# A change to a kernel

A Trainium2 kernel in raw Bass. Each change is traced through the code before it is run; then its result is given, and at the end why.

## The inputs

From the reference program:

~~~python
D_MODEL = 1024
BATCH = 1
SEQ = 256
DEPTH = 2
D_CONV = D_MODEL // 2
D_POOL = D_MODEL // 2
CONV_K = 31
POOL_WINDOWS = (2, 4, 8, 16)
N_POOL_GROUPS = len(POOL_WINDOWS)
POOL_GROUP = D_POOL // N_POOL_GROUPS
POOL_OUT_GROUP = D_MODEL // N_POOL_GROUPS
N_BRANCHES = 2
D_IN = 2 * D_CONV + D_POOL + N_BRANCHES * D_MODEL
N_EXPERT_GROUPS = 4
EXPERTS_PER_GROUP = 8
N_EXPERTS = N_EXPERT_GROUPS * EXPERTS_PER_GROUP
TOP_K = 2
D_EXPERT = D_MODEL // 4
N_MOD = 6
EPS = 1e-6
HEAD_DIM = 64
N_HEADS = D_MODEL // HEAD_DIM
SWA_Q_HEADS = N_HEADS // 2
SWA_KV_HEADS = max(1, SWA_Q_HEADS // 4)
MOBA_HEADS = N_HEADS - SWA_Q_HEADS
SWA_WIDTH = SWA_Q_HEADS * HEAD_DIM
SWA_KV_WIDTH = SWA_KV_HEADS * HEAD_DIM
MOBA_WIDTH = MOBA_HEADS * HEAD_DIM
MIX_WIDTH = SWA_WIDTH + MOBA_WIDTH
IN_COLS = SWA_WIDTH + 2 * SWA_KV_WIDTH + 3 * MOBA_WIDTH
SWA_WINDOW = 128
SWA_BLOCK = 128
MOBA_BLOCK = 256
MOBA_TOPK = 3
MOBA_Q_CHUNK = 128
T5_BUCKETS = 32
T5_MAX_DIST = 128
N_MOD_2 = 9
def setup_inputs(seed=0):
    out = dict(first_inputs(seed))
    for name, value in second_inputs(seed + 1).items():
        if name != "x":
            out[name + "_2"] = value
    return out
def setup_inputs(seed=0):
    import zlib
    import numpy as np
    out = dict(_drawn_inputs(seed))
    spreads = {}
    factors = {'conv_b': 4.547,
     'conv_ln_g': 3.743,
     'conv_ln_b': 7.085,
     'b_conv_out': 5.677,
     'b_router_group': 27.118,
     'b_router_expert': 6.597,
     'mix_b_in_2': 5.396,
     'attn_sinks_2': 4.4,
     'group_gain_2': 7.184,
     'ada_b_2': 2.836}
    for name, (base, spread) in spreads.items():
        noise = np.random.default_rng([zlib.crc32(name.encode()), seed]).standard_normal(out[name].shape)
        drawn = base * np.exp(spread * noise) if base else spread * noise
        out[name] = __import__('jax').numpy.asarray(drawn.astype(out[name].dtype))
    for name, factor in factors.items():
        out[name] = (out[name] * factor).astype(out[name].dtype)
    return out
~~~

## The kernel

This version passes the check below. Parts that the changes do not touch are left out, as marked.

~~~python
import itertools
import math
from contextlib import ExitStack
import numpy as np
import concourse.bass as bass
from concourse import mybir
F32 = mybir.dt.float32
F32R = mybir.dt.float32r
ALU = mybir.AluOpType
ACT = mybir.ActivationFunctionType
X = mybir.AxisListType.X
P = 128
T = 256
D = 1024
KD = D // P
TH = T // P
# ... lines 17 to 26 left out
GRP = 4
EPG = 8
# ... lines 29 to 42 left out
ARENA = 10560
WINDOWS_MAX = T // P
SLOTS = GRP * P
# ... lines 46 to 62 left out
HIGHS = 4
def up_piece(e, j):
    return j + (4 + 6 * (e - 1) if e else 0)
def down_piece(e, j):
    return j + (8 + 6 * e if e < NE - 1 else 4 + 6 * e)
PIECES_1 = down_piece(NE - 1, 2)
WIN_GROUPS = [[0, 2, 1], [3, 4, 5], [6, 7, 8], [9, 10, 11], [12, 13]]
ROWS_1 = dict(norm1=(0, 8), ada=(8, 48), conv_b=(56, 4), ln_g=(60, 4), ln_b=(64, 4), out_b=(68, 8),
              pool_s=(76, 8), norm2=(84, 8))
NR_1 = 92
ROWS_2 = dict(ada=(0, 72), pre=(72, 24), post=(96, 24))
# ... lines 74 to 84 stand in the diff
def build(nc, a, out, scratch):
    with ExitStack() as ctx:
        def sb(name, shape):
            return ctx.enter_context(nc.sbuf_tensor(name, shape, F32))
        def sem(name):
            return ctx.enter_context(nc.semaphore(name))
# ... lines 91 to 93 left out
        arena_at = nc.sbuf_base
        arena = sb("arena", [P, ARENA + 2 * KD * T])
# ... lines 96 to 98 left out
        silu_at = nc.sbuf_base - 4 * 4 * T
# ... lines 100 to 105 left out
        ones = sb("ones", [P, P])
# ... lines 107 to 118 left out
        rt = sb("rt", [P, 664])
        iota = sb("iota", [P, SLOTS])
        before = sb("before", [P, P])
        ahead = sb("ahead", [P, AHEAD * AC])
        cnext = sb("cnext", [P, KD])
        most = ctx.enter_context(nc.sbuf_tensor("most", [1, 1], mybir.dt.int32))
# ... lines 125 to 127 left out
        ps = ctx.enter_context(nc.psum_tensor("ps", [P, 8, 512], F32))
        wsp = nc.alloc_sbuf_tensor_at("wsp", [P, SPLITS, 2, PIECE], F32R, offset=arena_at)
        at = arena_at + 4 * SPLITS * 2 * PIECE
# ... lines 131 to 134 left out
        def carve(at, *shape):
            n = int(np.prod(shape))
            v = arena[:, at:at + n]
            if len(shape) == 2:
                v = v.rearrange("p (a b) -> p a b", a=shape[0])
            return v, at + n
        ga, at = carve(0, KD, T)
        gb, at = carve(at, KD, T)
        vpad, at = carve(at, KC, PAD + T)
        cv, at = carve(at, KC, T)
        sg, at = carve(at, KC, T)
        upad, at = carve(at, KC, UPAD + T)
        w1, at = carve(at, KC, UPAD + T)
        w2, at = carve(at, KC, UPAD + T)
        assert at <= ARENA
        hg, at = carve(0, WINDOWS_MAX, KD * SLOTS)
        hg = hg.rearrange("p w (k s) -> p w k s", k=KD)
        gsel, _ = carve(at, WINDOWS_MAX, TH * SLOTS)
        gsel = gsel.rearrange("p w (h s) -> p w h s", h=TH)
        yg, at = carve(at, WINDOWS_MAX, D)
        gselT, at = carve(at, WINDOWS_MAX, GRP * T)
        gselT = gselT.rearrange("p w (g t) -> p w g t", g=GRP)
        actT, at = carve(at, 2, WINDOWS_MAX * 2 * P)
# ... lines 158 to 163 stand in the diff
        at_act = at_gt + WINDOWS_MAX * GRP * T
        act_r = nc.alloc_sbuf_tensor_at("act_r", [P, 2, 2, 2 * P], F32R, offset=arena_at + 4 * at_act)
        free_at = [arena_at + 4 * v for v in (at_yg + D, at_gt + GRP * T, at_act + 8 * P)] + [silu_at + 4 * 2 * T]
        assert ARENA + KD * T <= at_act + 8 * P and at_act + 8 * P + PIECE <= ARENA + 2 * KD * T
        wsg = [nc.alloc_sbuf_tensor_at(f"wsg{i}", [P, PIECE], F32R, offset=v) for i, v in enumerate(free_at)]
        silu_1 = silu[:].rearrange("p a b t -> p (a b t)")[:, 0:2 * T].rearrange("p (a t) -> p a t", a=2)
        act_1 = act[:].rearrange("p a b t -> p (a b t)")[:, 2 * T:].rearrange("p (a t) -> p a t", a=2)
        ring_lo = nc.alloc_sbuf_tensor_at("ring_lo", [P, RING, BUF], F32R, offset=ring_at)
        qa, at = carve(0, 4, T)
        ka, at = carve(at, 1, T)
        va, at = carve(at, TH, P)
        qb, at = carve(at, 4, T)
        kb, at = carve(at, 4, T)
        vb, at = carve(at, TH, 2 * T)
        yT, at = carve(at, KD, T)
        sc, at = carve(at, 4, 384)
        pr, at = carve(at, 4, 384)
        pt, at = carve(at, 2, 384)
# ... lines 182 to 186 left out
        first_in, consts, init_t, init_v, bias_w, bias_r, bias_m, out_s, out_e, fin = (
            sem(n) for n in "first_in consts init_t init_v bias_w bias_r bias_m out_s out_e fin".split())
        arrived, all_in, layer_go = sem("arrived"), sem("all_in"), sem("layer_go")
        cleared = [sem(n) for n in NAMES] + [sem(n) for n in ("act_own", "dve_own", "pool_own", "pe_own")]
        S = Named(**{n: s for n, s in zip(NAMES, cleared)})
        act_own, dve_own, pool_own, pe_own = cleared[-4:]
        block = ctx.enter_context(nc.Block())
        class Own:
# ... lines 195 to 199 left out
            def wait(self):
                self.eng.wait_ge(self.s, self.n)
            def link(self, ins):
                self(ins)
                self.wait()
        def turn(blk, l, unit):
            return l * ((UNITS_1, UNITS_2)[blk] // RING) + (0, L * UNITS_1 // RING)[blk] + unit // RING
        def wait_landed(eng, blk, l, unit, extra=0, parts=(0, 1)):
            for part in parts:
                eng.wait_ge(landed[unit % RING][part], (turn(blk, l, unit) + extra + 1) * (32, 16)[part])
# ... lines 210 to 215 stand in the diff
            eng.drain().then_inc(arrived, 1)
            if clears:
                eng.wait_ge(arrived, (n + 1) * 4)
                eng.sem_inc(all_in, 1)
                first, last = cleared[0].num, cleared[-1].num
                assert last - first == len(cleared) - 1
                eng.sem_clear(range(first, last + 1))
# ... lines 223 to 247 left out
        def high_piece(slot, j, view=None):
            v = wsg[slot][:] if view is None else wsg[slot][:].bitcast(view)
            return v.rearrange("p (g k n) -> p g k n", g=2, k=2) if j < 4 else v
        def split_part(slot, part, n, view=None):
# ... lines 252 to 259 left out
        def _(sp):
            def acquire(blk, l, unit, extra=0, parts=(0, 1)):
                for part in parts:
                    sp.wait_ge(free[unit % RING][part], turn(blk, l, unit) + extra + 1)
            def send(unit, i, dst, src):
                sp.dma_start(dst, src).then_inc(landed[unit % RING][i // 2], 16)
# ... lines 266 to 335 left out
            def rows_2(l):
                lc = bass.ds(l, 1)
                def put(dst, src):
                    sp.dma_start(dst, src).then_inc(rows_in, 16)
# ... lines 340 to 452 left out
        def _(pe):
# ... lines 454 to 461 left out
            def sum_squares(n, parts=1, bank=2, order=range(KD)):
                for i, k in enumerate(order):
                    pe.wait_ge(S.sq, 8 * n + i + 1)
                    half = k * parts // KD
                    per = KD // parts
                    last = mm(ps[:, bank, half * T:half * T + T], ones[:], tA[:, k, :],
                              start=(i % per == 0), stop=(i % per == per - 1))
                last.then_inc(S.sum, 1)
# ... lines 470 to 512 left out
            def experts(l, nw):
                def up(e, j0, j1):
# ... lines 515 to 522 left out
                    for j in range(j0, j1):
# ... lines 524 to 526 left out
                        for k in (2 * j, 2 * j + 1):
                            if nw == 1:
# ... lines 529 to 531 left out
                                dst = ps[:, e % 2, :]
# ... lines 533 to 540 left out
                def turn_act(e):
# ... lines 542 to 546 left out
                    for w in range(nw):
                        src = act_1[:, e % 2, :] if nw == 1 else act[:, e % 2, w, :]
# ... lines 549 to 552 left out
                def down_slots(e):
# ... lines 554 to 559 left out
                    first, final = e % EPG == 0, e % EPG == EPG - 1
                    for c in range(2):
                        p = down_piece(e, c)
                        if nw == 1:
                            pe.wait_ge(S.wlo, p + 1)
                            hi, lo = (act_r[:, e % 2, part, c * P:(c + 1) * P] for part in range(2))
                            for n in range(2):
                                cols = slice(n * 512, (n + 1) * 512)
                                w_hi, w_lo = high_piece(p % HIGHS, 4)[:, cols], low_piece(unit, 4 + c)[:, cols]
                                dst = ps[:, 4 + n, :]
# ... lines 570 to 579 left out
                def scatter(g):
                    pe.wait_ge(S.yg, g + 1)
                    for p in range(4):
                        if 4 * g + p >= 2:
                            pe.wait_ge(S.xs, 4 * g + p - 1)
                        bank = 6 + p % 2 if nw == 1 else 3 - p % 2
# ... lines 586 to 590 left out
                        last.then_inc(S.sc_t, 1)
# ... lines 592 to 628 left out
            with pe.Fori(0, L) as l:
# ... lines 630 to 704 left out
                for j in range(4):
# ... lines 706 to 709 left out
                        last = project(ps[:, j, c * T:(c + 1) * T],
                                       lambda k: w3(unit)[:, j % 3, k, c * P:(c + 1) * P], lambda k: ga[:, k, :])
                    last.then_inc(S.o_t, 1)
                    if j >= 2:
                        pe.wait_ge(S.o_t, j + 1)
# ... lines 715 to 731 stand in the diff
                        at = hf * D + k * P
                        last = pe.transpose(ps[:, at // 512, at % 512:at % 512 + P], h[:, k, hf * P:(hf + 1) * P],
                                            ident[:])
                        if k % 4 == 3:
# ... lines 736 to 762 stand in the diff
                        for g in range(GRP):
                            for hf in range(TH):
                                at = w * NE + g * EPG
                                last = mm(ps[:, 4, at:at + EPG], gsel[:, w, hf, g * P:(g + 1) * P],
# ... lines 767 to 774 stand in the diff
                before_moe = own.n
                with pe.If(fullest > P):
                    gather(2)
                    experts(l, 2)
                after_moe, own.n = own.n, before_moe
                with pe.Else():
                    gather(1)
                    experts(l, 1)
# ... lines 783 to 786 left out
            with pe.Fori(0, L) as l:
# ... lines 788 to 790 left out
                for f in range(2):
# ... lines 792 to 795 left out
                    def dn(e, at, count, done, first=False, final=False):
                        pe.wait_ge(S.act, done)
                        down(at, count, (base + e) % 2, first, final)
                    if f:
                        pe.wait_ge(S.prod, base)
                    gate_up(0, pb, KD * f)
                    pe.wait_ge(S.prod, base + 1)
                    gate_up(4, pb + 4)
                    dn(0, 8, pb + 8, base + 1, first=True)
                    with pe.Fori(0, 2) as i:
                        for j in range(4):
                            pe.wait_ge(S.prod, i * 4 + base + j + 2)
# ... lines 808 to 812 left out
                    pe.wait_ge(S.prod, base + 10)
# ... lines 814 to 831 left out
                    m0, m1, m2 = MIX_2
# ... lines 833 to 853 left out
                    wait_landed(pe, 1, l, m1)
# ... lines 855 to 861 left out
                    wait_landed(pe, 1, l, m2)
                    evicted(S.vv, 1)
                    pair(2, m2, 0, 0)
                    for hf in range(TH):
                        evicted(S.qk, 4 + hf)
                        project(ps[:, 3 * (1 - hf), :], lambda k: h[:, k, hf * P:(hf + 1) * P],
                                lambda k: w3(m2)[:, 1:3, k, :]).then_inc(S.mm, 1)
# ... lines 869 to 880 left out
                    for i in range(NH + 3):
                        if i < NH:
                            q, k, _ = head(i)
                            if i >= 2:
                                pe.wait_ge(S.sc, i - 1)
# ... lines 886 to 888 left out
                        if 0 <= t < NH:
# ... lines 890 to 892 left out
                            if t >= 2:
                                pe.wait_ge(S.pt, t - 1)
# ... lines 895 to 899 left out
                        if t >= 0:
                            _, _, v = head(t)
                            pe.wait_ge(S.pt, t + 1)
# ... lines 903 to 905 left out
                            bank = t // 2 % 2
                            mm(ps[r:r + HD, bank, 0:T], v(0), pt[:, t % 2, 0:T], start=True, stop=False)
                            mm(ps[r:r + HD, bank, P:T], v(1), pt[:, t % 2, T:384], start=False, stop=True
                               ).then_inc(S.pv, 1)
                    sum_squares(3, 2)
                    for k in range(KD):
                        pe.wait_ge(S.yn, k + 1)
# ... lines 913 to 931 left out
        def _(eng):
            own = Own(eng, act_own)
            act_ = nc.scalar.activation
            def square(k, src):
                act_(tA[:, k, :], src, ACT.Square).then_inc(S.sq, 1)
            def squares(src, ready=None, first=0):
                for k in range(KD):
                    if ready is not None:
                        eng.wait_ge(ready, first + k)
                    square(k, src(k))
            def squares_added(n):
                for k in X_ORDER:
                    if k < POOL_ADDS:
                        eng.wait_ge(S.xp, POOL_ADDS * n + k + 1)
                    else:
                        eng.wait_ge(S.xd, (KD - POOL_ADDS) * n + k - POOL_ADDS + 1)
# ... lines 948 to 965 left out
            def high(at, count, l, unit, n, extra=0):
                if n in (0, 4):
                    wait_landed(eng, 1, l, unit, extra, (n // 4,))
                if not isinstance(count, int) or count >= SPLITS:
                    eng.wait_ge(S.wused, count - SPLITS + 1)
                act_(split_part(at % SPLITS, 0, n), piece(unit, n), ACT.Identity).then_inc(S.whi, 1)
            def gate_silu(slot, count):
                eng.wait_ge(S.wused, count)
                act_(silu[:, slot, :, :], ps[:, 0:2, 0:T], ACT.Silu).then_inc(S.sil, 1)
            def high_act(slot, count, pieces=None):
                eng.wait_ge(S.prod, count)
                if pieces is not None:
                    eng.wait_ge(S.wused, pieces)
                act_(asp[:, slot, 0], silu[:, slot, :, :], ACT.Identity).then_inc(S.ph, 1)
            def gather(nw):
                for w in range(nw):
                    eng.wait_ge(S.gt_t, w + 1)
                    for j in range(2):
# ... lines 984 to 993 stand in the diff
                        act_(silu_1[:, e % 2, :], ps[:, e % 2, 0:256], ACT.Silu).then_inc(S.sil, 1)
                        return
                    for w in range(nw):
                        last = act_(silu[:, e % 2, w, :], ps[:, w, 0:256], ACT.Silu)
                    last.then_inc(S.sil, 1)
                def high_parts(n0, n1):
                    for n in range(n0, min(n1, PIECES_1) if nw == 1 else n0):
                        e, j = piece_of(n)
                        if j in (0, 4):
                            wait_landed(eng, 0, l, EXPERT_1[e], parts=(j // 4,))
                        if n >= HIGHS:
                            eng.wait_ge(S.wused, n - HIGHS + 1)
                        act_(high_piece(n % HIGHS, j), piece(EXPERT_1[e], j), ACT.Identity).then_inc(S.whi, 1)
                def results(e):
                    eng.wait_ge(S.wused, down_piece(e, 1) + 1)
                    for w in range(nw):
# ... lines 1010 to 1016 stand in the diff
                    high_parts(done, done + 2)
                    if e and e % EPG == 0:
                        results(e - 1)
                    high_parts(done + 2, up_piece(e + 1, 1) + HIGHS)
                    eng.wait_ge(S.at_t, e + 1)
                    if nw == 1:
                        act_(act_r[:, e % 2, 0, :], ps[:, 2, 0:2 * P], ACT.Identity).then_inc(S.at, 1)
                    else:
                        act_(actT[:, e % 2, 0:nw], ps[:, 2, 0:nw * 256].rearrange("p (w c n) -> p w c n", w=nw, c=2),
                             ACT.Identity).then_inc(S.at, 1)
                    high_parts(max(done + 2, up_piece(e + 1, 1) + HIGHS), up_piece(e + 1, 3) + HIGHS)
                results(NE - 1)
            eng.wait_ge(init_t, 1)
            act_(cvec[:], ps[:, 4, 0:16], ACT.Silu).then_inc(init_v, 1)
            eng.wait_ge(init_v, 1)
            act_(fvec[:], ps[:, 4, 16:24], ACT.Identity).then_inc(init_v, 1)
# ... lines 1033 to 1035 left out
            with eng.Fori(0, L) as l:
# ... lines 1037 to 1045 left out
                for pair in range(2):
                    eng.wait_ge(S.proj, 5 + pair)
                    eng.wait_ge(S.upad, 1)
                    act_(upad[:, 2 * pair:2 * pair + 2, UPAD:], ps[:, pair, :].rearrange("p (c t) -> p c t", c=2),
                         ACT.Identity).then_inc(S.ev, 1)
                for i in range(6, 14):
# ... lines 1052 to 1055 left out
                    if i == 11:
                        for c in range(KC):
                            eng.wait_ge(S.lnc, c + 1)
                            act_(sg[:, c, :], cv[:, c, :], ACT.Square).then_inc(S.lnq, 1)
# ... lines 1060 to 1072 left out
                root(1, bank=6)
                table(ACT.Exp)
                shift(1, 24, 6)
                for j in range(4):
                    eng.wait_ge(S.ht_t, j + 1)
                    act_(tA.rearrange("p k t -> p (k t)")[:, j * 512:(j + 1) * 512], ps[:, j, :], ACT.Identity
# ... lines 1079 to 1084 stand in the diff
                eng.wait_ge(S.route, 1)
                fullest = eng.value_load(most[0:1, 0:1], min_val=0, max_val=T)
                before_moe = own.n
                with eng.If(fullest > P):
                    gather(2)
# ... lines 1090 to 1095 stand in the diff
                boundary(eng, own, l + 1)
            table(ACT.Sqrt)
            squares(xk)
            root(0)
            boundary(eng, own, L + 1)
            with eng.Fori(0, L) as l:
# ... lines 1102 to 1104 left out
                for f in range(2):
# ... lines 1106 to 1152 left out
                    for k in range(KD):
                        if k % 2 == 0 and k < 6:
                            eng.wait_ge(S.dn, 3 * f + k // 2 + 1)
                        elif k == 6:
                            eng.wait_ge(S.wused, pb + PIECES_FF)
# ... lines 1158 to 1167 left out
                    for n, (dst, c0, bank, name) in enumerate(tiles):
                        eng.wait_ge(S.mm, n + 1)
                        cs = range(1 if name == "k" else 2)
# ... lines 1171 to 1173 left out
                        last.then_inc(S.qk, 1)
                    eng.wait_ge(small[1], (l + 1) * (16 * SMALL_2))
                    for i in range(NH + 3):
                        if i < NH:
                            st = stat[:, i % 4, :]
                            eng.wait_ge(S.nm, i + 1)
# ... lines 1180 to 1189 left out
                        if 0 <= t < NH:
                            eng.wait_ge(S.T, t + 1)
                            if t >= 2:
                                eng.wait_ge(S.pv, t - 1)
                            act_(pt[:, t % 2, :], ps[:, 6 + t % 2, 0:384], ACT.Identity).then_inc(S.pt, 1)
                        t = i - 3
                        if t >= 0 and t % 2:
                            eng.wait_ge(S.pv, t + 1)
                            act_(yT[:, t // 2, :], ps[:, t // 2 % 2, 0:T], ACT.Identity).then_inc(S.y, 1)
# ... lines 1199 to 1211 left out
        def _(eng):
# ... lines 1213 to 1238 left out
            def keep_ahead(n, bank):
                eng.wait_ge(S.ada_sum, n)
                v_.tensor_copy(ahead[:], ps[:, bank, 0:AHEAD * AC]).then_inc(S.ada_mod, 1)
# ... lines 1242 to 1246 left out
            def normalize(n, k0=0, k1=KD):
                if k0 == 0:
                    own.wait()
# ... lines 1250 to 1253 left out
            def low(at, count, unit, n):
                eng.wait_ge(S.whi, count + 1)
                v_.tensor_tensor(split_part(at % SPLITS, 1, n), piece(unit, n), split_part(at % SPLITS, 0, n, F32),
                                 ALU.subtract).then_inc(S.wlo, 1)
                if n in (3, 5):
                    eng.wait_ge(S.wlo, count + 1)
                    release(eng, unit, (n // 4,))
            def product(slot, count):
                eng.wait_ge(S.sil, count)
                v_.tensor_tensor(silu[:, slot, :, :], silu[:, slot, :, :], ps[:, 0:2, T:2 * T], ALU.mult
                                 ).then_inc(S.prod, 1)
            def low_act(slot, count):
                eng.wait_ge(S.ph, count)
                v_.tensor_tensor(asp[:, slot, 1], silu[:, slot, :, :], asp[:, slot, 0].bitcast(F32), ALU.subtract
                                 ).then_inc(S.act, 1)
            def low_tokens(p, at, n, k0, k1):
                for k in range(k0, k1):
                    eng.wait_ge(S.h, KD * n + k + 1)
                    v_.scalar_tensor_tensor(hsp[:, 1, k, :], h[:, k, :], mod[:, at + k:at + k + 1],
                                            hsp[:, 0, k, :].bitcast(F32), ALU.add, ALU.subtract
                                            ).then_inc(S.hl, 1)
            def copy_vectors(n_a, n_b):
# ... lines 1276 to 1278 left out
                own.wait()
            v_.memset(ones[:], 1.0).then_inc(consts, 1)
            v_.memset(eps[:], EPS).then_inc(consts, 1)
            eng.wait_ge(init_t, 2)
            v_.tensor_tensor(ga.rearrange("p k t -> p (k t)")[0:NH, 0:384], ps[0:NH, 5, 0:384],
                             gb.rearrange("p k t -> p (k t)")[0:NH, 0:384], ALU.add).then_inc(bias_w, 1)
# ... lines 1285 to 1301 left out
            with eng.Fori(0, L) as l:
# ... lines 1303 to 1325 left out
                def conv(c):
                    own(v_.tensor_scalar(cv[:, c, :], vpad[:, c, 0:T], vB[:, c:c + 1],
                                         row(vA, ROWS_1, "conv_b", c), ALU.mult, ALU.add))
                    for j in range(1, TAPS):
                        own.wait()
# ... lines 1331 to 1353 left out
                for c in range(KC):
                    v_.tensor_tensor(cv[:, c, :], cv[:, c, :], rstd[:, 0:T], ALU.mult).then_inc(S.lnz, 1)
# ... lines 1356 to 1371 left out
                ahead1(1)
                for j in range(KD):
                    eng.wait_ge(S.o_t, j // 2 + 1)
                    v_.scalar_tensor_tensor(x[:, j, :], ps[:, j // 2, j % 2 * T:j % 2 * T + T],
                                            mod[:, 16 + j:17 + j], x[:, j, :], ALU.mult, ALU.add
# ... lines 1377 to 1386 stand in the diff
                d2, e2 = rt[:, 88:90], rt[:, 90:92]
                gmax, gsum, gmin = rt[:, 92:94], rt[:, 94:96], rt[:, 96:98]
                m1, c1, m2, c2 = (rt[:, 98 + 2 * i:100 + 2 * i] for i in range(4))
                wa, wb = rt[:, 106:108], rt[:, 108:110]
                og = rt[:, 112:120].rearrange("p (h n) -> p h n", h=TH)
                o1, o2, tin, cand = (rt[:, 120 + 16 * i:136 + 16 * i].rearrange("p (h n) -> p h n", h=TH)
                                     for i in range(4))
                cm8 = rt[:, 184:200].rearrange("p (h n) -> p h n", h=TH)
                cg = rt[:, 200:208].rearrange("p (h n) -> p h n", h=TH)
                sel = rt[:, 208:272].rearrange("p (h g e) -> p h g e", h=TH, g=GRP)
                rank = rt[:, 272:280].rearrange("p (h n) -> p h n", h=TH)
                slot = rt[:, 280:280 + 2 * WINDOWS_MAX].rearrange("p (w h) -> p w h", h=TH)
# ... lines 1399 to 1401 left out
                def first_of(dst, values, top, c, tmp, n):
                    own.link(v_.tensor_tensor(tmp, values, wide(top, n), ALU.is_equal))
                    for hf in range(TH):
                        own(v_.scalar_tensor_tensor(tmp[:, hf, :], tmp[:, hf, :], -64.0, iota[:, 0:n],
                                                    ALU.mult, ALU.add))
                    own.wait()
                    own.link(v_.tensor_reduce(c, tmp, X, ALU.min))
                    for hf in range(TH):
                        own(v_.tensor_scalar(tmp[:, hf, :], tmp[:, hf, :], c[:, hf:hf + 1], None, ALU.is_equal))
                    own.wait()
                    own.link(v_.tensor_copy(dst, tmp))
                eng.wait_ge(S.log_t, 1)
                for hf in range(TH):
                    own(v_.tensor_tensor(lg[:, hf, :], ps[:, 4, hf * NL:(hf + 1) * NL], rb[:], ALU.add))
                own.wait()
                own.link(v_.tensor_reduce(gmax, lg[:, :, 0:GRP], X, ALU.max))
                v_.tensor_tensor(dg.rearrange("p (h n) -> p h n", h=TH), lg[:, :, 0:GRP], wide(gmax, GRP),
                                 ALU.subtract).then_inc(S.log, 1)
                first_of(og, lg[:, :, 0:GRP], gmax, gmin, cg, GRP)
                eng.sem_inc(S.sel, 1)
                for hf in range(TH):
# ... lines 1423 to 1432 stand in the diff
                own.link(v_.scalar_tensor_tensor(r2, r2, float(P), r1, ALU.mult, ALU.add))
                for w in range(WINDOWS_MAX):
                    own.link(v_.tensor_scalar(slot[:, w, :], r1, float(P), -8192.0 if w == 0 else 8192.0,
# ... lines 1436 to 1451 stand in the diff
                own.link(v_.scalar_tensor_tensor(wa, e2, 1.0, gsum, ALU.add, ALU.mult))
                own.link(v_.reciprocal(wa, wa))
                own.link(v_.tensor_tensor(wb, wa, e2, ALU.mult))
                for hf in range(TH):
                    own.link(v_.tensor_scalar(cm8[:, hf, :], o1[:, hf, :], wa[:, hf:hf + 1], None, ALU.mult))
                    last = v_.scalar_tensor_tensor(cm8[:, hf, :], o2[:, hf, :], wb[:, hf:hf + 1], cm8[:, hf, :],
                                                   ALU.mult, ALU.add)
                    if hf == 0:
                        own(last)
                last.then_inc(S.cs_t, 1)
                def experts(nw):
                    def low_parts(n0, n1):
                        for n in range(n0, min(n1, PIECES_1) if nw == 1 else n0):
                            e, j = piece_of(n)
                            eng.wait_ge(S.whi, n + 1)
# ... lines 1467 to 1476 stand in the diff
                            eng.wait_ge(S.at_t, e - 1)
                        for w in range(nw):
                            to = act_1[:, e % 2, :] if nw == 1 else act[:, e % 2, w, :]
                            gate = silu_1[:, e % 2, :] if nw == 1 else silu[:, e % 2, w, :]
                            last = v_.scalar_tensor_tensor(to, gate, cslot[:, w, e:e + 1],
                                                           ps[:, e % 2 if nw == 1 else w, 256:512],
                                                           ALU.mult, ALU.mult)
                        last.then_inc(S.act, 1)
                    def low_turned(e):
                        eng.wait_ge(S.at, e + 1)
                        v_.tensor_tensor(act_r[:, e % 2, 1, :], ps[:, 2, 0:2 * P], act_r[:, e % 2, 0, :].bitcast(F32),
                                         ALU.subtract).then_inc(S.atl, 1)
                    def add_group(g):
                        for p in range(4):
                            eng.wait_ge(S.sc_t, 4 * g + p + 1)
                            if g:
                                eng.wait_ge(S.xs, 4 * g + p - 3)
                            bank = 6 + p % 2 if nw == 1 else 3 - p % 2
                            for c in range(2):
                                k = 2 * p + c
                                last = v_.scalar_tensor_tensor(x[:, k, :], ps[:, bank, c * T:(c + 1) * T],
                                                               mod[:, 40 + k:41 + k], x[:, k, :],
                                                               ALU.mult, ALU.add)
                                if c == 0:
                                    own(last)
# ... lines 1502 to 1508 stand in the diff
                        if nw == 2 and added is not None:
                            add_group(added)
                        low_parts(up_piece(e, 3) + HIGHS, up_piece(e + 1, 0) + HIGHS)
                        if nw == 1:
                            if added is not None:
                                add_group(added)
                            low_parts(max(up_piece(e, 3), up_piece(e + 1, 0)) + HIGHS, up_piece(e + 1, 1) + HIGHS)
# ... lines 1516 to 1521 stand in the diff
                    experts(2)
                after_moe, own.n = own.n, before_moe
                with eng.Else():
                    experts(1)
                assert own.n == after_moe
# ... lines 1527 to 1532 left out
            with eng.Fori(0, L) as l:
                def mod2(n):
                    ada_mod(n, 0, 3)
                def post(n, j, factor, gate_at, ready=None):
# ... lines 1537 to 1540 left out
                    for k in range(KD):
                        v_.scalar_tensor_tensor(h[:, k, :], ps[:, 4 + k // 2, k % 2 * T:k % 2 * T + T],
                                                gs[:, k:k + 1], rstd[:, 0:T], ALU.mult, ALU.mult
                                                ).then_inc(S.post, 1)
                    for k in range(POOL_ADDS, KD):
                        eng.wait_ge(S.post, KD * j + k + 1)
                        v_.tensor_tensor(x[:, k, :], x[:, k, :], h[:, k, :], ALU.add).then_inc(S.xd, 1)
# ... lines 1548 to 1550 left out
                for f in range(2):
# ... lines 1552 to 1632 left out
                    eng.wait_ge(S.qk, 3)
# ... lines 1634 to 1636 left out
                    last.then_inc(S.vv, 1)
                    for hf in range(TH):
                        eng.wait_ge(S.mm, 8 + hf)
                        v_.tensor_tensor(vb[:, hf, :], ps[:, 3 * (1 - hf), :], vbias[:, P:], ALU.add
                                         ).then_inc(S.vv, 1)
                    ada_mod(11, 0, 7)
                    for i in range(NH + 1):
                        if i < NH:
                            st = stat[:, i % 4, :]
                            bank = ps[:, 4 + i % 2, :]
# ... lines 1647 to 1649 left out
                            v_.scalar_tensor_tensor(sc[:, i % 4, T:384], bank[:, T:384], HD ** -0.5,
                                                    bias[:, i, P:T], ALU.mult, ALU.add).then_inc(S.sc, 1)
                            eng.wait_ge(S.sc, i + 1)
# ... lines 1653 to 1659 left out
                            last.then_inc(S.nm, 1)
# ... lines 1661 to 1672 left out
                    for k in range(KD):
                        v_.scalar_tensor_tensor(yT[:, k, :], yT[:, k, :], row(vB, ROWS_3, "gain", k),
                                                rstd[:, k // 4 * T:k // 4 * T + T], ALU.mult, ALU.mult
                                                ).then_inc(S.yn, 1)
# ... lines 1677 to 1680 left out
        def _(eng):
            g_ = nc.gpsimd
# ... lines 1683 to 1686 left out
            own.wait()
# ... lines 1688 to 1700 left out
            with eng.Fori(0, L) as l:
                g_.memset(upad[:, :, 0:UPAD], 0.0).then_inc(S.upad, 1)
# ... lines 1703 to 1706 left out
                src = upad
                for s in range(KC):
                    dst = (w1, w2)[s % 2]
                    own.wait()
                    own(g_.tensor_tensor(dst[:, s:, 1 << s:], src[:, s:, 1 << s:], src[:, s:, 0:UPAD + T - (1 << s)],
                                         ALU.add))
                    src = dst
                own.wait()
                for g, w in enumerate(WINDOWS):
                    s = (w1, w2)[g % 2]
                    own(g_.tensor_tensor(w1[:, g, UPAD:2 * UPAD], s[:, g, UPAD:2 * UPAD], invc[:, g, :], ALU.mult))
                    own(g_.tensor_scalar(w1[:, g, 2 * UPAD:], s[:, g, 2 * UPAD:], 1.0 / w, 1.0, ALU.mult, ALU.mult))
                own.wait()
                g_.tensor_tensor(w1[:, :, UPAD:], w1[:, :, UPAD:], upad[:, :, UPAD:], ALU.subtract
                                 ).then_inc(S.pooled, 1)
                for j in range(4):
# ... lines 1723 to 1728 stand in the diff
                    if e:
                        eng.wait_ge(S.wused, down_piece(e - 1, 1) + 1)
                        release(eng, EXPERT_1[e - 1], (1,))
                eng.wait_ge(S.wused, down_piece(NE - 1, 1) + 1)
                release(eng, EXPERT_1[NE - 1], (1,))
                boundary(eng, own, l + 1)
            boundary(eng, own, L + 1)
            with eng.Fori(0, L) as l:
                for n in range(3):
                    for k in range(POOL_ADDS):
                        eng.wait_ge(S.post, KD * n + k + 1)
                        g_.tensor_tensor(x[:, k, :], x[:, k, :], h[:, k, :], ALU.add).then_inc(S.xp, 1)
# ... lines 1741 to 1773 left out
~~~

## The check

Each version is built for the chip and then run in the instruction-level simulator with its race detector on. The run must end, and the outputs must be finite and agree with the reference within bounds. A version can fail by a data race, a semaphore race, a deadlock, NaN or inf, wrong values, a read of memory that it has not written, or a refusal by the build. The simulator fills memory that was never written with NaN and refuses most reads of bytes that still belong to an earlier tile.

## Change 1, to the kernel above

~~~diff
--- before.py
+++ after.py
@@ -74,11 +74,12 @@
 NR_2 = 120
 ROWS_3 = dict(q=(0, 4), k=(4, 1), qb=(5, 4), kb=(9, 4), gain=(13, 8))
 NR_3 = 21
+LOW_BY_ACT = 3
 ROW_LOADS = 9
 SMALL_1, SMALL_2 = 4, 5
 NAMES = ("vec_t vec ada_acc ada_sum ada_mod sq sum std rstd hn h proj ev v conv ln1 lnc lnq ln2 lnd lnr lnz lns "
          "upad pooled yb_t yb ya_t ya mix o_t xm log_t log ada_part lexp pad ht_t ht sel rank route gath_t gath "
-         "gt_t gt cs_t cs gathl whi wlo wused prod ph hl atl sil act at_t at yg sc_t xs xe mm qk vv S sc nm e p T pt pv y yn post xp xd dn end").split()
+         "gt_t gt cs_t cs gathl whi wlo wused prod ph hl atl sil act at_t at yg sc_t xs xe mm qk vv S sc nm e p T pt pv y yn post xp xd dn gsel hth htl end").split()
 class Named(dict):
     def __getattr__(self, name):
         return self[name]
@@ -158,6 +159,10 @@
         actT = actT.rearrange("p s (w c n) -> p s w c n", w=WINDOWS_MAX, c=2)
         assert at <= ARENA + 2 * KD * T
         htok = tA.rearrange("p k t -> p (k t)").rearrange("p (h d) -> p h d", h=TH)
+        hth = nc.alloc_sbuf_tensor_at("hth", [P, TH, D], F32R, offset=silu_at)
+        htl = nc.alloc_sbuf_tensor_at("htl", [P, TH, D], F32R, offset=arena_at + 4 * (ARENA + KD * T))
+        gsel_r = nc.alloc_sbuf_tensor_at("gsel_r", [P, WINDOWS_MAX, TH, SLOTS], F32R,
+                                         offset=arena_at + 4 * WINDOWS_MAX * KD * SLOTS)
         hsg = nc.alloc_sbuf_tensor_at("hsg", [P, 2, KD, SLOTS], F32R, offset=arena_at)
         at_yg = WINDOWS_MAX * KD * SLOTS
         at_gt = at_yg + WINDOWS_MAX * D
@@ -210,6 +215,8 @@
         def release(eng, unit, parts=(0, 1)):
             for part in parts:
                 eng.sem_inc(free[unit % RING][part], 1)
+        def highs_read(k):
+            return k + 1 + min(k + 1, LOW_BY_ACT)
         def units_in(u):
             return u - 1 if u >= AHEAD else 1
         def boundary(eng, own, n, clears=False):
@@ -715,17 +722,16 @@
                         release(pe, unit)
                     if j == 1:
                         ahead_later(0)
+                sum_squares(1, bank=6)
                 ahead_later(1)
                 ahead_later(2)
                 pe.wait_ge(S.ada_mod, units_in(7))
-                sum_squares(1, bank=6)
                 pe.wait_ge(small[0], (l + 1) * (16 * SMALL_1))
-                for hf in range(TH):
-                    for k in range(KD):
-                        if hf == 0:
-                            pe.wait_ge(S.h, KD + k + 1)
+                for k in range(KD):
+                    pe.wait_ge(S.h, KD + k + 1)
+                    for hf in range(TH):
                         last = mm(ps[:, 4, hf * NL:(hf + 1) * NL], h[:, k, hf * P:(hf + 1) * P], wr[:, k, :],
-                                  start=(k == 0), stop=(k == KD - 1))
+                                  start=(k == 0 and hf == 0), stop=(k == KD - 1), skip_group_check=True)
                 last.then_inc(S.log_t, 1)
                 for hf in range(TH):
                     for k in range(KD):
@@ -736,27 +742,38 @@
                             last.then_inc(S.ht_t, 1)
                 pe.wait_ge(S.sel, 1)
                 og = rt[:, 112:120].rearrange("p (h n) -> p h n", h=TH)
-                mm(ps[:, 4, 0:GRP], before[:], og[:, 0, :], start=True, stop=True)
-                mm(ps[:, 4, GRP:2 * GRP], before[:], og[:, 1, :], start=True, stop=False)
-                mm(ps[:, 4, GRP:2 * GRP], ones[:], og[:, 0, :], start=False, stop=True)
                 mm(ps[:, 4, 2 * GRP:3 * GRP], ones[:], og[:, 0, :], start=True, stop=False)
-                mm(ps[:, 4, 2 * GRP:3 * GRP], ones[:], og[:, 1, :], start=False, stop=True).then_inc(S.rank, 1)
+                mm(ps[:, 4, 2 * GRP:3 * GRP], ones[:], og[:, 1, :], start=False, stop=True)
+                mm(ps[:, 4, 0:2 * GRP], before[:], rt[:, 112:120], start=True, stop=False, skip_group_check=True)
+                mm(ps[:, 4, GRP:2 * GRP], ones[:], og[:, 0, :], start=False, stop=True, skip_group_check=True
+                   ).then_inc(S.rank, 1)
                 def gather(nw):
                     for w in range(nw):
+                        pe.wait_ge(S.gsel, w + 1)
                         for g in range(GRP):
                             for hf in range(TH):
                                 last = pe.transpose(ps[:, 6 + g // 2, g % 2 * T + hf * P:g % 2 * T + (hf + 1) * P],
                                                     gsel[:, w, hf, g * P:(g + 1) * P], ident[:])
                         last.then_inc(S.gt_t, 1)
+                        pe.wait_ge(S.hth, TH)
+                        pe.wait_ge(S.htl, TH)
                         for k in range(KD):
                             n = w * KD + k
-                            if n >= 4:
-                                pe.wait_ge(S.gathl if nw == 1 else S.gath, n - 3)
-                            for hf in range(TH):
-                                last = mm(ps[:, k % 4, :], htok[:, hf, :].rearrange("p (q k) -> p k q", k=KD)[:, k, :],
-                                          gsel[:, w, hf, :],
-                                          start=(hf == 0), stop=(hf == TH - 1))
-                            last.then_inc(S.gath_t, 1)
+                            if nw == 2 and n >= 4:
+                                pe.wait_ge(S.gath, n - 3)
+                            elif nw == 1 and k >= 2:
+                                pe.wait_ge(S.gath, highs_read(k - 2))
+                                if k - 2 >= LOW_BY_ACT:
+                                    pe.wait_ge(S.gathl, k - 2 - LOW_BY_ACT + 1)
+                            for part, src in enumerate((hth, htl)):
+                                dst = ps[:, 2 * (k % 2) + part if nw == 1 else k % 4, :]
+                                for hf in range(TH):
+                                    first = hf == 0 and (nw == 1 or part == 0)
+                                    final = hf == TH - 1 and (nw == 1 or part == 1)
+                                    last = mm(dst, src[:, hf, :].rearrange("p (q k) -> p k q", k=KD)[:, k, :],
+                                              gsel_r[:, w, hf, :], start=first, stop=final)
+                                if nw == 1 or part == 1:
+                                    last.then_inc(S.gath_t, 1)
                         pe.wait_ge(S.gt, 2 * w + 2)
                     pe.wait_ge(S.cs_t, 1)
                     for w in range(nw):
@@ -767,8 +784,9 @@
                                           rt[:, 184 + hf * EPG:184 + (hf + 1) * EPG], start=(hf == 0),
                                           stop=(hf == TH - 1))
                     last.then_inc(S.cs, 1)
-                    pe.wait_ge(S.gathl if nw == 1 else S.gath, KD * nw)
-                pe.wait_ge(S.ht, 4)
+                    pe.wait_ge(S.gath, highs_read(KD - 1) if nw == 1 else KD * nw)
+                    if nw == 1:
+                        pe.wait_ge(S.gathl, KD - LOW_BY_ACT)
                 pe.wait_ge(S.route, 1)
                 pe.wait_ge(S.ada_mod, units_in(7) + 1)
                 fullest = pe.value_load(most[0:1, 0:1], min_val=0, max_val=T)
@@ -984,10 +1002,14 @@
                         act_(gselT[:, w, 2 * j:2 * j + 2, :], ps[:, 6 + j, :].rearrange("p (g t) -> p g t", g=2),
                              ACT.Identity).then_inc(S.gt, 1)
                     for k in range(KD):
-                        eng.wait_ge(S.gath_t, w * KD + k + 1)
-                        act_(hsg[:, 0, k, :] if nw == 1 else hg[:, w, k, :], ps[:, k % 4, :], ACT.Identity
-                             ).then_inc(S.gath, 1)
-            def experts(l, nw):
+                        if nw == 2:
+                            eng.wait_ge(S.gath_t, w * KD + k + 1)
+                            act_(hg[:, w, k, :], ps[:, k % 4, :], ACT.Identity).then_inc(S.gath, 1)
+                            continue
+                        for part in range(2 if k < LOW_BY_ACT else 1):
+                            eng.wait_ge(S.gath_t, 2 * k + part + 1)
+                            act_(hsg[:, part, k, :], ps[:, 2 * (k % 2) + part, :], ACT.Identity).then_inc(S.gath, 1)
+            def experts(l, nw, early=False):
                 def silu_slots(e):
                     eng.wait_ge(S.wused, up_piece(e, 3) + 1)
                     if nw == 1:
@@ -1010,7 +1032,11 @@
                         last = act_(yg[:, w, :].rearrange("p (n m) -> p n m", n=2), ps[:, 4 + 2 * w:6 + 2 * w, :],
                                     ACT.Identity)
                     last.then_inc(S.yg, 1)
-                high_parts(0, up_piece(0, 3) + HIGHS)
+                if early:
+                    eng.wait_ge(S.gsel, WINDOWS_MAX)
+                    high_parts(0, 2)
+                    return
+                high_parts(2, up_piece(0, 3) + HIGHS)
                 for e in range(NE):
                     done = up_piece(e, 3) + HIGHS
                     silu_slots(e)
@@ -1079,6 +1105,9 @@
                          ).then_inc(S.ht, 1)
                 eng.wait_ge(S.log, 1)
                 act_(rt[:, 80:88], rt[:, 72:80], ACT.Exp).then_inc(S.lexp, 1)
+                eng.wait_ge(S.ht, 4)
+                for hf in range(TH):
+                    act_(hth[:, hf, :], htok[:, hf, :], ACT.Identity).then_inc(S.hth, 1)
                 eng.wait_ge(S.log, 2)
                 act_(rt[:, 90:92], rt[:, 88:90], ACT.Exp).then_inc(S.lexp, 1)
                 table(ACT.Silu)
@@ -1090,6 +1119,7 @@
                     experts(l, 2)
                 after_moe, own.n = own.n, before_moe
                 with eng.Else():
+                    experts(l, 1, early=True)
                     gather(1)
                     experts(l, 1)
                 assert own.n == after_moe
@@ -1377,10 +1407,10 @@
                                             ).then_inc(S.xm, 1)
                     if j == 3:
                         ahead1(2)
-                keep_ahead(8, 5)
                 gains(32, row(vA, ROWS_1, "norm2", 0, KD))
                 invert(1)
                 normalize(1)
+                keep_ahead(8, 5)
                 eng.wait_ge(small[0], (l + 1) * (16 * SMALL_1))
                 lg = rt[:, 0:72].rearrange("p (h n) -> p h n", h=TH)
                 dg, eg = rt[:, 72:80], rt[:, 80:88]
@@ -1423,10 +1453,17 @@
                     for g in range(GRP):
                         own(v_.tensor_scalar(sel[:, hf, g, :], lg[:, hf, GRP + g * EPG:GRP + (g + 1) * EPG],
                                              og[:, hf, g:g + 1], None, ALU.mult))
+                own.wait()
+                own.link(v_.tensor_reduce(tin, sel.rearrange("p h g e -> p h e g"), X, ALU.add))
+                own.link(v_.tensor_reduce(m1, tin, X, ALU.max))
+                first_of(o1, tin, m1, c1, cand, EPG)
+                own.link(v_.scalar_tensor_tensor(tin, o1, -3e38, tin, ALU.mult, ALU.add))
+                own.link(v_.tensor_reduce(m2, tin, X, ALU.max))
+                v_.tensor_tensor(d2, m2, m1, ALU.subtract).then_inc(S.log, 1)
                 eng.wait_ge(S.rank, 1)
                 own(v_.tensor_reduce(rt[:, 296:297], ps[:, 4, 2 * GRP:3 * GRP], X, ALU.max))
                 own.link(v_.tensor_tensor(rank, ps[:, 4, 0:2 * GRP].rearrange("p (h n) -> p h n", h=TH), og, ALU.mult))
-                own(v_.tensor_copy(most[0:1, 0:1], rt[0:1, 296:297]))
+                v_.tensor_copy(most[0:1, 0:1], rt[0:1, 296:297]).then_inc(S.route, 1)
                 own.link(v_.tensor_reduce(r1, rank, X, ALU.add))
                 own.link(v_.tensor_tensor(rank, og, iota[:, 0:GRP].unsqueeze(1).to_broadcast([P, TH, GRP]), ALU.mult))
                 own.link(v_.tensor_reduce(r2, rank, X, ALU.add))
@@ -1436,16 +1473,9 @@
                                               ALU.is_ge, ALU.mult))
                     own.link(v_.scalar_tensor_tensor(slot[:, w, :], r2, -float(P) * w - (8192.0 if w else 0.0),
                                                      slot[:, w, :], ALU.add, ALU.add))
-                for w in range(WINDOWS_MAX):
                     for hf in range(TH):
-                        last = v_.tensor_scalar(gsel[:, w, hf, :], iota[:], slot[:, w, hf:hf + 1], None, ALU.is_equal)
-                last.then_inc(S.route, 1)
-                own.link(v_.tensor_reduce(tin, sel.rearrange("p h g e -> p h e g"), X, ALU.add))
-                own.link(v_.tensor_reduce(m1, tin, X, ALU.max))
-                first_of(o1, tin, m1, c1, cand, EPG)
-                own.link(v_.scalar_tensor_tensor(tin, o1, -3e38, tin, ALU.mult, ALU.add))
-                own.link(v_.tensor_reduce(m2, tin, X, ALU.max))
-                v_.tensor_tensor(d2, m2, m1, ALU.subtract).then_inc(S.log, 1)
+                        last = v_.tensor_scalar(gsel_r[:, w, hf, :], iota[:], slot[:, w, hf:hf + 1], None, ALU.is_equal)
+                    last.then_inc(S.gsel, 1)
                 first_of(o2, tin, m2, c2, cand, EPG)
                 eng.wait_ge(S.lexp, 2)
                 own.link(v_.tensor_reduce(gsum, eg.rearrange("p (h n) -> p h n", h=TH), X, ALU.add))
@@ -1467,10 +1497,10 @@
                             v_.tensor_tensor(low_piece(EXPERT_1[e], j), piece(EXPERT_1[e], j),
                                              high_piece(n % HIGHS, j, F32), ALU.subtract).then_inc(S.wlo, 1)
                     if nw == 1:
-                        for k in range(KD):
-                            eng.wait_ge(S.gath, k + 1)
-                            v_.tensor_tensor(hsg[:, 1, k, :], ps[:, k % 4, :], hsg[:, 0, k, :].bitcast(F32),
-                                             ALU.subtract).then_inc(S.gathl, 1)
+                        low_parts(0, 1)
+                        for k in range(LOW_BY_ACT, KD):
+                            eng.wait_ge(S.gath_t, 2 * k + 2)
+                            v_.tensor_copy(hsg[:, 1, k, :], ps[:, 2 * (k % 2) + 1, :]).then_inc(S.gathl, 1)
                     def weigh(e):
                         eng.wait_ge(S.sil, e + 1)
                         if e >= 2:
@@ -1502,7 +1532,7 @@
                             last.then_inc(S.xs, 1)
                     eng.wait_ge(S.cs, 1)
                     own.link(v_.tensor_copy(cslot[:, 0:nw, :], ps[:, 4, 0:nw * NE].rearrange("p (w n) -> p w n", w=nw)))
-                    low_parts(0, up_piece(0, 3) + HIGHS)
+                    low_parts(1, up_piece(0, 3) + HIGHS)
                     for e in range(NE):
                         added = e // EPG - 1 if e % EPG == 1 and e > EPG else None
                         weigh(e)
@@ -1516,6 +1546,7 @@
                             low_turned(e)
                         low_parts(max(up_piece(e, 3), up_piece(e + 1, 1)) + HIGHS, up_piece(e + 1, 3) + HIGHS)
                     add_group(GRP - 1)
+                eng.wait_ge(S.route, 1)
                 fullest = eng.value_load(most[0:1, 0:1], min_val=0, max_val=T)
                 before_moe = own.n
                 with eng.If(fullest > P):
@@ -1723,6 +1754,10 @@
                     eng.wait_ge(S.ya, 2 * j + 2)
                     g_.tensor_tensor(ga[:, 2 * j:2 * j + 2, :], ga[:, 2 * j:2 * j + 2, :], gb[:, 2 * j:2 * j + 2, :],
                                      ALU.add).then_inc(S.mix, 1)
+                for hf in range(TH):
+                    eng.wait_ge(S.hth, hf + 1)
+                    g_.tensor_tensor(htl[:, hf, :], htok[:, hf, :], hth[:, hf, :].bitcast(F32), ALU.subtract
+                                     ).then_inc(S.htl, 1)
                 for e in range(NE):
                     eng.wait_ge(S.wused, up_piece(e, 3) + 1)
                     release(eng, EXPERT_1[e], (0,))
~~~

### Trace

1. The diff in order.
 - Names: `LOW_BY_ACT = 3`; new semaphores `gsel`, `hth`, `htl`.
 - Buffers: F32R tensors `hth` (at `silu_at`), `htl` (at arena word `ARENA + KD * T`), `gsel_r` (over `gsel`). Helper `highs_read`.
 - PE: `sum_squares(1, bank=6)` earlier; logits in bank 4 with k outermost; rank matmuls regrouped; the gather becomes high and low products, two `gath_t` increments per k when `nw == 1`, in banks `2*(k%2)+part`; end waits change.
 - ACT: gather evicts low parts for k<3; `experts(..., early=True)` splits pieces 0 and 1 before the gather; writes `hth`.
 - DVE: `keep_ahead(8, 5)` later; routing reordered; `route` moves to the `most` copy; `gsel_r` signals `gsel`; it copies low parts for k>=3; `low_parts(0, 1)` goes early; waits `route`.
 - Pool: writes `htl`.

2. Addresses in arena words. `WINDOWS_MAX`=2, `KD`=8, `SLOTS`=512. `hsg` is 2*8*512: 0..8192. `gsel_r` begins at 2*8*512=8192 and holds 2*2*512=2048: 8192..10240, the same words as `gsel`. `at_yg`=8192, `at_gt`=10240, `at_act`=10240+2048=12288, `act_r` 12288..13312. `htl` begins at 10560+2048=12608 and holds 2*1024: 12608..14656, exactly the arena's end.
 `wsg` slots: 0 at 9216, 1 at 11264, 2 at 13312, 3 at word 512 of `silu`. A slot has at least 1024 columns, since `high_piece(.., 4)[:, cols]` reaches 1024. So slot 0 overlays `gsel_r` window 1, slot 1 lies in `gselT` window 1, slot 2 (13312..14336) overlays `htl`, and slot 3 overlays `hth`.

3. Logits. Does the interleaving lose a sum? `start=(k == 0 and hf == 0)` clears bank 4 bits once; hf=1 at k=0 finds clear bits and overwrites; later trips add. The Trainium skill's PSUM page gives that rule. Rank: columns 8..12 finish first, then `before` over 0..8 starts with a clear, and `ones` adds onto 4..8. Column 8..12 data survive, because only bits are cleared. Closed.

4. Order of `keep_ahead` and `normalize`. Can PE and DVE wait on each other? PE now issues the sum before `ahead_later(1)` and `ahead_later(2)`, so normalize has its input without `ada_mod`; `keep_ahead(8, 5)` follows, and PE waits `ada_mod` only after sending the products. No cycle on the printed lines.

5. Routing. `tin`, `m1`, `o1`, `d2` come before `rank`; exp of `d2` on ACT is still after `log` 2. ACT writes `hth` before that exp and waits there for `ht` 4, which its own evictions give. `route` is incremented after the `most` copy, which follows an `own.link` on `rank` that also waits for the `rt[:, 296:297]` reduction. All readers of `most` printed wait `route` 1. Closed.

6. Writers of the new names. `hth`: ACT, from `htok` after `ht` 4. `htl`: Pool, after `hth` hf+1, from `htok` and `hth`. PE waits `hth` 2 and `htl` 2 before the products, and `gsel` w+1 before the transposes and so before `gsel_r`. Every byte read has a writer. Where `tA` lies is on left-out lines; an elementwise overlay of `htl` on `htok` would be read before written element by element.

7. Gather bank reuse, `nw == 1`. k=0: banks 0,1, `gath_t` 1,2. k=2 waits `gath` `highs_read(0)`=2: both evictions of k=0. k=5 waits `highs_read(3)`=7 and `gathl` 1: ACT increments are 2+2+2+1=7 after k=3, and DVE has copied k=3. k=7 waits `highs_read(5)`=9 and `gathl` 3. The end waits `highs_read(7)`=11 and `gathl` 5: 6+5=11 and 8-3=5. Counts agree, and within each k>=3 ACT and DVE use different banks. Closed.

8. Early split. ACT waits `gsel` 2, then writes slots 0 and 1. Does anyone still read `gsel` window 1? With `nw == 1` the transposes, products and `cs` matmuls use w=0, words 8192..9216; slot 0 starts at 9216. Slot 1 lies in words 11264..12288; `gselT` with w=0 ends at 11264, and PE's transposes of `h` ended before `ht_t` 4, which ACT has awaited. DVE's `low_parts(0, 1)` waits `whi` 1, given before ACT's gather, so the new DVE wait does not close a cycle.

9. The later slots. After `gather(1)` ACT enters `experts(l, 1)` with `high_parts(2, ...)`. What has ACT awaited by then? Its loop is `for part in range(2 if k < LOW_BY_ACT else 1): eng.wait_ge(S.gath_t, 2 * k + part + 1)`. First trip: 1 and 2. k=2: 5 and 6. k=3: only 7. k=7: only 15.
 PE gives 15 on the part 0 product of k=7, from `hth`, and 16 on the part 1 product, from `htl`. ACT never awaits 16; DVE does.

10. Piece 2. `n=2`, e=0, j=2: `if j in (0, 4)` is false, so no landing wait; `if n >= HIGHS` is 2>=4, false, so no `wused` wait. ACT goes straight to `act_(high_piece(2, 2), ...)`, writing words 13312..14336. PE's part 1 of k=7 reads `htl` columns 8q+7: for hf=0, words 12608+8q+7, so q=88 gives 13319, inside the slot; for hf=1 the range is 13632..14656, mostly inside it.
 Does anything else order them? The intervening ACT instruction evicts k=7 part 0 and needs only 15. `gathl` 5 depends on 16 but ACT does not wait for it, and `wait_landed` concerns the DMA. PE may still be streaming the k=7 low product. The earlier version waited for the last `gath_t` of k=7 before any slot was written; that cover is lost. The engines run independently, per the Trainium skill's architecture page, so ACT's write and PE's read are unordered.

11. Slot 3 over `hth`: its last readers are part 0 products, covered by 15, as matmuls complete in program order per the Trainium skill's TensorE page. `act_r` over `htl` from 12608: written only after `at_t`, which PE issues after its gather. The `nw == 2` path waits every `gath_t` and does not use these slots. Only slot 2 is exposed.

12. Forecast: the sums, counts and routing look sound. The unordered pair is ACT writing `wsg[2]` while PE reads `htl` for k=7 part 1, on every layer that takes the `nw == 1` path. A race detector should name it before any numeric difference is compared.

Verdict before the run: it fails with a data race (chance of passing: 10 in 100).

### Result

The version read memory that it had not written, or went out of bounds.

~~~text
RuntimeError: Attempt to read data for sbuf tensor arena (id: 8) accessed memory that's potentially conflicting with
  - gsel_r_54 (line 164, 
~~~

## Trying a fix

The message refuses a read through `arena`, id 8, of bytes that belong to `gsel_r`; 54 is the message's suffix, 164 the allocation line, and the rest is cut. Both names cover arena words 8192 to 10240. The change moved DVE's selection writes to `gsel_r`, but PE's transposes and the `S.cs` matmuls still read `gsel`, a view of `arena`. Waiting for `S.gsel` orders the write, yet leaves the owner unchanged. Step 2 noted the shared words, and step 6 accepted the reads. A repair can read through the owner: both sites take `gsel_r` bitcast to F32, so the new F32R products stay. Steps 9 and 10 also found a separate exposed pair, `wsg[2]` against `htl`; ACT must await `gath_t` 16 before piece 2.

~~~diff
--- before.py
+++ after.py
@@ -754,5 +754,5 @@
                             for hf in range(TH):
                                 last = pe.transpose(ps[:, 6 + g // 2, g % 2 * T + hf * P:g % 2 * T + (hf + 1) * P],
-                                                    gsel[:, w, hf, g * P:(g + 1) * P], ident[:])
+                                                    gsel_r[:, w, hf, g * P:(g + 1) * P].bitcast(F32), ident[:])
                         last.then_inc(S.gt_t, 1)
                         pe.wait_ge(S.hth, TH)
@@ -781,5 +781,5 @@
                             for hf in range(TH):
                                 at = w * NE + g * EPG
-                                last = mm(ps[:, 4, at:at + EPG], gsel[:, w, hf, g * P:(g + 1) * P],
+                                last = mm(ps[:, 4, at:at + EPG], gsel_r[:, w, hf, g * P:(g + 1) * P].bitcast(F32),
                                           rt[:, 184 + hf * EPG:184 + (hf + 1) * EPG], start=(hf == 0),
                                           stop=(hf == TH - 1))
@@ -1037,4 +1037,5 @@
                     high_parts(0, 2)
                     return
+                eng.wait_ge(S.gath_t, 2 * KD)
                 high_parts(2, up_piece(0, 3) + HIGHS)
                 for e in range(NE):
~~~

Both remaining `gsel` reads now use the writer's name, with the same bytes and F32 operands. The added wait asks for 2*8=16, the total on either path: two per k for `nw == 1`, one per k over two windows otherwise. PE needs no further ACT step between 15 and 16, so no cycle arises. What remains is a fault on left-out lines, such as where `tA` or the low pieces lie, or another one the first refusal hid. Chance of passing: 77 in 100.

The patched version passed the check.

The run confirms that the three hunks together pass the check; no hunk was run alone, and the patched version was not run on a chip. The bitcast reads only quiet the ownership check; the wait orders the `wsg[2]` write after the last product's read of `htl`. The try's "must" for `gath_t` 16 is too strict: on the `nw == 1` path, awaiting `gathl` 5 would order the write too, since DVE gives it only after `gath_t` 16. The carve of `gsel` has no printed reader left.

## Why change 1 failed

The check's description decides: the simulator refuses most reads of bytes that belong to another tensor, even when write and read are ordered. Before the change, DVE wrote and PE read the selection through one name. For this fault only the checker objects.

For the second fault the rule is order: a write over a buffer must be ordered after the buffer's last read. The added wait supplies that order.

The trace in hindsight. Step 2 found that `gsel_r` holds "the same words as `gsel`" but drew nothing from that about the reads through `gsel`. Step 6 then took PE's wait on `gsel` as covering the transposes, assuming that equal bytes suffice, and concluded "Every byte read has a writer". It never asked under which name.

The kernel itself showed the convention: ACT writes `act_r[:, e % 2, 0, :]` and `low_turned` reads `act_r[:, e % 2, 0, :].bitcast(F32)`, keeping the tensor that was written.

Steps 9 and 10 named a second fault, and their count holds: the sixteenth increment is not awaited before piece 2. Whether the detector would have reported the pair was not tested.

Step 12's forecast of a data race missed a read refused on every schedule.

To carry over. When a change redirects a write to a new tensor laid over an old view, check every remaining reader of the old name: in this simulator equal addresses and a correct semaphore do not make most such reads legal.
